# A change to a kernel

A Trainium2 kernel in raw Bass. Each change is traced through the code before it is run; then its result is given, and at the end why.

## The inputs

From the reference program:

~~~python
D_MODEL = 1024
BATCH = 1
SEQ = 512
DEPTH = 1
GRID_W = 64
CTX_LEN = 256
RET_HEADS = 4
RET_QK_DIM = 128
RET_V_DIM = 256
RET_CHUNK = 128
ROPE_THETA = 10000.0
RET_QK_W = RET_HEADS * RET_QK_DIM
RET_V_W = RET_HEADS * RET_V_DIM
SGU_GROUPS = 4
SGU_CHUNK = 128
SGU_WIDTH = 1024
N_EXPERTS = 16
EC_CAPACITY_FACTOR = 2
D_EXPERT = 1024
LN_EPS = 1e-6
DEEPNORM_ALPHA = (2.0 * DEPTH) ** 0.25
DEEPNORM_BETA = (8.0 * DEPTH) ** -0.25
IN_WIDTHS = (RET_QK_W, RET_QK_W, RET_V_W, RET_V_W, SGU_WIDTH, SGU_WIDTH, D_MODEL, D_MODEL)
IN_OFFSETS = tuple(sum(IN_WIDTHS[:i + 1]) for i in range(len(IN_WIDTHS) - 1))
D_IN = sum(IN_WIDTHS)
kernel_name = "hybrid_retention_sgu_ecmoe_dit"
~~~

The reference program's inputs, by name, type and shape:

~~~text
x: float32 [1, 512, 1024]
c: float32 [1, 1024]
ctx: float32 [1, 256, 1024]
c_ctx: float32 [1024]
w_ada: float32 [1, 1024, 6144]
b_ada: float32 [1, 6144]
w_in: float32 [1, 1024, 7168]
b_in: float32 [1, 7168]
ret_decay_f: float32 [1, 4]
ret_decay_b: float32 [1, 4]
ret_gn_w: float32 [1, 1024]
ret_gn_b: float32 [1, 1024]
sgu_ln_w: float32 [1, 1024]
sgu_ln_b: float32 [1, 1024]
sgu_w: float32 [1, 4, 128, 128]
sgu_b: float32 [1, 4, 128]
w_pa: float32 [1, 1024, 1024]
w_pb: float32 [1, 1024, 1024]
w_o: float32 [1, 1024, 1024]
b_o: float32 [1, 1024]
ln1_w: float32 [1, 1024]
ln1_b: float32 [1, 1024]
w_router: float32 [1, 1024, 16]
b_router: float32 [1, 16]
w_gate: float32 [1, 16, 1024, 1024]
w_up: float32 [1, 16, 1024, 1024]
w_down: float32 [1, 16, 1024, 1024]
ln2_w: float32 [1, 1024]
ln2_b: float32 [1, 1024]
~~~

## The kernel

This version passes the check below. Parts that the changes do not touch are left out, as marked.

~~~python
from contextlib import ExitStack
import numpy as np
import concourse.bass as bass
from concourse import mybir
F32 = mybir.dt.float32
F32R = mybir.dt.float32r
ALU = mybir.AluOpType
ACT = mybir.ActivationFunctionType
AX_X = mybir.AxisListType.X
P = 128
BANKS = 8
BANK = 512
# ... lines 13 to 17 left out
CAPACITY_FACTOR = 2
# ... lines 19 to 22 left out
class Jobs:
    def __init__(self):
        self.number, self.bank, self.drainer = {}, {}, {}
        self.names, self.turn = [], 0
    def add(self, name, drainer, bank=None, banks=BANKS):
        if bank is None:
            bank = self.turn % banks
            self.turn = bank + 1
        self.number[name] = len(self.names) + 1
        self.bank[name], self.drainer[name] = bank, drainer
        self.names.append(name)
    def full(self, name):
# ... lines 35 to 53 left out
    both = np.stack([cos, cos], 2).reshape(seq, heads_dim)
# ... lines 55 to 58 left out
def mixer_and_experts(nc, t):
    x_d, ctx_d, out_d = t["x"], t["ctx"], t["out"]
    _, SEQ, D = x_d.shape
# ... lines 62 to 64 left out
    NE = t["w_gate"].shape[1]
    FE = t["w_gate"].shape[3]
    DK = 128
    DV = t["ret_gn_w"].shape[1] // HEADS
    QW, VW = HEADS * DK, HEADS * DV
    GROUPS = t["sgu_w"].shape[1]
    T, C, K = SEQ // P, CTX // P, D // P
    CAP = CAPACITY_FACTOR * SEQ // NE
    PAIRS = NE // 2
    CHUNKS = 12
    assert (T, C, K, CAP, QW, VW, FE) == (4, 2, 8, 64, 512, 1024, 1024)
    OFF_Q, OFF_K, OFF_V = 0, QW, 2 * QW
# ... lines 77 to 93 left out
    J.add("cols", "act", banks=7)
    for i in range(T + C):
        for h in range(2):
            J.add(("xT", i, h), "act", banks=7)
# ... lines 98 to 162 left out
    with ExitStack() as ctx:
# ... lines 164 to 172 left out
        def sem(name):
            return ctx.enter_context(nc.semaphore(name))
        ps = ctx.enter_context(nc.psum_tensor("banks", [P, BANKS, BANK], F32))
        ident_slots = small("ident_slots", [P, P + 64 + 4])
        ident = ident_slots[:, 0:P]
# ... lines 178 to 262 left out
        xa = at(96, "xa", [P, T, D])
# ... lines 264 to 274 left out
        RING = 8
        ring_at = (64, 80, 128, 48, 168, 184, 144, 112)
        ring = [at(kib, f"ring{n}", [P, 2, 2, FE]) for n, kib in enumerate(ring_at)]
        sel = at(24, "sel", [P, T, P], F32R)
        sel_t = at(26, "sel_t", [P, SEQ], F32R)
# ... lines 280 to 283 left out
        ye_hi = at(160, "ye_hi", [P, D], F32R)
        xs = at(200, "xs", [P, K, P])
        hid_t = at(200, "hid_t", [P, K, P])
        ye_lo = at(200, "ye_lo", [P, D], F32R)
        ln2_rows = at(64, "ln2_rows", [P, 2, D])
        raw_landed = [sem(f"raw_landed{i}") for i in range(RAW)]
        ring_landed = [sem(f"ring_landed{i}") for i in range(RING)]
# ... lines 291 to 313 left out
        var_ready = sem("var_ready")
        rstd_ready = sem("rstd_ready")
        eps_added = sem("eps_added")
        x_normed = sem("x_normed")
        raw_scaled = sem("raw_scaled")
        ada_used = sem("ada_used")
        c_spread = sem("c_spread")
        h_made = sem("h_made")
        h_split = sem("h_split")
        hi_made = sem("hi_made")
        lo_made = sem("lo_made")
        half_used = sem("half_used")
        exp_in = sem("exp_in")
        exp_out = sem("exp_out")
        masks_made = sem("masks_made")
        roped = sem("roped")
        kz_made = sem("kz_made")
        q_made = sem("q_made")
        o_normed = sem("o_normed")
        ret_made = sem("ret_made")
        gated = sem("gated")
        gelu_done = sem("gelu_done")
        vs_scaled = sem("vs_scaled")
        vs_made = sem("vs_made")
        sgu_made = sem("sgu_made")
        y_made = sem("y_made")
        rows_summed = sem("rows_summed")
        w_applied = sem("w_applied")
        b_applied = sem("b_applied")
        nmr_made = sem("nmr_made")
        normed = sem("normed")
        h2_copied = sem("h2_copied")
        acc_scaled = sem("acc_scaled")
        h2_split = sem("h2_split")
        out_ready = sem("out_ready")
        last_ready = sem("last_ready")
        dve_step = sem("dve_step")
        act_step = sem("act_step")
        chunk_used = sem("chunk_used")
        pair_full = sem("pair_full")
        pair_act = sem("pair_act")
# ... lines 355 to 360 stand in the diff
        def wait_drained(eng, job):
            eng.wait_ge(drained_by[J.drainer[job]], J.drained(job))
        def bank(job):
            return ps[:, J.bank[job], :]
        def last_job(g):
            return (g, T + C - 1) if g in WITH_CTX else (g, 3)
        def wait_raw(eng, use):
            n = raw_at[use]
            eng.wait_ge(raw_landed[n % RAW], 16 * (n // RAW + 1))
        def raw_slot(use):
            return raw[:, raw_at[use] % RAW, :]
        OUT_USES = [(g, half) for g in ("wo0", "wo1") for half in range(2)]
        def wait_scaled(eng, use):
            if use in OUT_USES:
                eng.wait_ge(raw_scaled, OUT_USES.index(use) + 1)
        def parts(gi, half):
            return 4 * (half + 1) if gi == 0 else K + 2 * (gi - 1) + half + 1
        def wait_weights_free(eng, gi, half):
            if gi == 0:
                return
            if half == 0:
                eng.wait_ge(half_used, gi)
            else:
                wait_full(eng, last_job(ORDER[gi - 1]))
        vec = nc.vector
        act_e = nc.scalar
        pool_e = nc.gpsimd
        block = ctx.enter_context(nc.Block())
        expert_w = [t[n].rearrange("l e (c k p) f -> (l e) c p k f", k=2, p=P) for n in ("w_gate", "w_up", "w_down")]
        VECTORS = ((0, t["c"][0]), (8, t["c_ctx"]), (16, t["b_ada"][0, 0:2 * D]), (32, t["b_in"][0, OFF_G:OFF_G + 2 * D]),
                   (48, t["b_in"][0, OFF_GA:OFF_GA + 2 * D]), (64, t["ret_gn_w"][0]), (72, t["ret_gn_b"][0]))
        def load_vectors(eng, vectors):
            for first, v in vectors:
                n = v.shape[0] // P
                eng.dma_start(vec_rows[first:first + n, :], v.rearrange("(r n) -> r n", n=P)).then_inc(vec_landed, 16)
        @block.sync
        def _(sp):
            w_ada = t["w_ada"][0]
            sp.dma_start(ident_slots[:, :], t["shape_table"][:, 0:P + 68]).then_inc(ident_landed, 16)
            load_vectors(sp, VECTORS[:4])
            for n, use in enumerate(raw_uses):
# ... lines 402 to 421 left out
            def load_chunk(i, c):
                pair, m = c // CHUNKS, c % CHUNKS
                for e in range(2):
                    sp.dma_start(ring[c % RING][:, e, :, :], expert_w[m // 4][4 * i + (2 * pair + e), m % 4])\
                        .then_inc(ring_landed[c % RING], 16)
            for c in range(2 * CHUNKS):
# ... lines 428 to 437 left out
                if c >= RING:
                    sp.wait_ge(chunk_used, c - RING + 1)
                load_chunk(0, c)
            with sp.Fori(1, PAIRS // 2) as i:
                for c in range(2 * CHUNKS):
                    sp.wait_ge(chunk_used, 2 * CHUNKS * i + (c - RING + 1))
                    load_chunk(i, c)
            sp.wait_ge(chunk_used, CHUNKS * PAIRS - RING + 1)
# ... lines 446 to 448 left out
            for i in range(T):
# ... lines 450 to 453 left out
                sp.dma_start(out_v[i], xa[:, i, :]).then_inc(stored, 16)
            sp.wait_ge(stored, 16 * T)
        @block.gpsimd
        def _(pool):
# ... lines 458 to 510 left out
            pool.dma_start(xa[:, :, :], x_d[0].rearrange("(t p) d -> p t d", p=P)).then_inc(xa_landed, 16)
# ... lines 512 to 518 left out
            def ln1_bias(i):
                pool.wait_ge(w_applied, i + 1)
                pool_e.tensor_tensor(xa[:, i, :], xa[:, i, :], ln_rows[:, 1, :], ALU.add).then_inc(b_applied, 1)
# ... lines 522 to 534 left out
            for i in range(T):
                rsqrt(l_rstd[:, 2 * T + i:2 * T + i + 1], l_moments[:, 2 * T + i, 1:2], 1)
                if i >= 1:
                    pool.wait_ge(w_applied, T - 1 + i)
                    pool_e.tensor_tensor(xa[:, i - 1, :], xa[:, i - 1, :], ln2_rows[:, 1, :], ALU.add)\
                        .then_inc(out_ready, 1)
        @block.scalar
        def _(act):
# ... lines 543 to 566 left out
            for k in range(K):
# ... lines 568 to 574 left out
                cut = slice((k % 4) * 512, (k % 4 + 1) * 512)
                act_e.activation(w_hi[:, k // 4, cut], raw_slot((ORDER[0], k // 4))[:, cut], ACT.Copy).then_inc(hi_made, 1)
# ... lines 577 to 591 left out
            def retention():
                def transposed(h):
                    for name, dst in (("qT", q_t), ("kT", k_t)):
                        wait_full(act, (name, h))
                        act_e.activation(dst[:, h % 2, :], bank((name, h)), ACT.Copy).then_inc(act_drained, 1)
# ... lines 597 to 667 left out
                if g == "u1":
                    for i in ROW_JOBS:
                        wait_full(act, ("row", i))
                        act_e.activation(mod_rows[:, i * 512:(i + 1) * 512], bank(("row", i)), ACT.Copy)\
                            .then_inc(act_drained, 1)
                    wait_full(act, "cols2")
                    act_e.activation(mod2[:, 0:8], bank("cols2")[:, 0:8], ACT.Copy)
                    act_e.activation(mod2[:, 8:16], bank("cols2")[:, 8:16], ACT.Copy, bias=1.0)\
                        .then_inc(act_drained, 1)
            def normalise(n, dst, src):
                act.wait_ge(nmr_made, LATE.index(n) + 1)
                act_e.activation(dst, src, ACT.Identity, scale=l_rstd[:, n:n + 1], bias=l_nmr[:, n:n + 1])\
                    .then_inc(normed, 1)
            def modulated(dst, src, k):
                return act_e.activation(dst, src, ACT.Identity, scale=mod2[:, 8 + k:9 + k], bias=mod2[:, k:k + 1])
            def router_operand(i):
                for h in range(2):
                    wait_full(act, ("h2T", i, h))
                    for k in range(4):
                        ins = modulated(h2_t[:, i % 2, 4 * h + k, :], bank(("h2T", i, h))[:, k * P:(k + 1) * P], 4 * h + k)
                    ins.then_inc(act_drained, 1)
            def router_logits(i):
                wait_full(act, ("lg", i))
                act_e.activation(logits_t[:, i * P:(i + 1) * P], bank(("lg", i))[0:NE, 0:P], ACT.Identity,
                                 bias=b_router[:, :]).then_inc(act_drained, 1)
            act.wait_ge(router_landed, 32)
            wait_drained(act, "cols2")
            for i in range(T + 2):
                if i < T:
                    normalise(2 * i, xa[:, i, :], xa[:, i, :])
                if i >= 2:
                    router_logits(i - 2)
                if 1 <= i <= T:
                    normalise(2 * i - 1, h2[:, i - 1, :], xa[:, i - 1, :])
                    router_operand(i - 1)
            wait_drained(act, "lgT")
            act_e.activation(logits[:, :, :], logits[:, :, :], ACT.Exp).then_inc(exp_out, 1)
            wait_full(act, "affT")
            act_e.activation(aff_t[:, :], bank("affT")[0:NE, :], ACT.Copy).then_inc(act_drained, 1)
            for i in range(T):
                act_e.activation(h2_hi[:, i, :], h2[:, i, :], ACT.Copy).then_inc(h2_copied, 1)
# ... lines 709 to 715 stand in the diff
                        .then_inc(pair_act, 1)
                act.wait_ge(pair_full, full + 3)
                for k in range(4):
                    ins = modulated(xs[:, k, :], ps[:, 2, k * P:(k + 1) * P], k)
                ins.then_inc(pair_act, 1)
                act.wait_ge(pair_full, full + 5)
                act_e.activation(sel_t[:, :], ps[:, 6, :], ACT.Copy).then_inc(pair_act, 1)
                act.wait_ge(chunk_used, 24 * i + (12 * pair + 4))
                for h in range(2):
                    act_e.activation(silu_s[:, h * 512:(h + 1) * 512], ps[:, h, :], ACT.Silu).then_inc(pair_act, 1)
                for h in range(2):
                    act.wait_ge(pair_full, full + (7 + h))
# ... lines 728 to 741 stand in the diff
            def step(ins):
                steps[0] += 1
                ins.then_inc(dve_step, 1)
                dve.wait_ge(dve_step, steps[0])
            def moments_of(src, st, mo):
                n = src.shape[1] // 512 or 1
                for j in range(n):
                    ins = vec.bn_stats(st[:, j, :] if n > 1 else st, src[:, j * 512:(j + 1) * 512])
                step(ins)
                vec.bn_aggr(mo, st.rearrange("p a b -> p (a b)") if n > 1 else st).then_inc(var_ready, 1)
            groups_of_var = [0]
            def normalise(dst, src, mo, rs):
                groups_of_var[0] += 1
                dve.wait_ge(rstd_ready, groups_of_var[0])
                return vec.tensor_scalar(dst, src, mo[:, 0:1], rs, ALU.subtract, ALU.mult)
            wait_drained(dve, "cols")
            vec.tensor_copy(c_wide[:, :, :].rearrange("p k (x n) -> p k x n", x=2),
                            cols[:, 0:16].rearrange("p (x k) -> p k x", x=2).unsqueeze(3)
                            .broadcast_to([P, K, 2, 16])).then_inc(c_spread, 1)
            for i in range(T + C + 1):
                if i < T + C:
                    dve.wait_ge(x_landed[i], 16)
                    moments_of(x_in[:, i, :], stats[:, i, :, :], moments[:, i, :])
                if i >= 1:
                    normalise(x_in[:, i - 1, :], x_in[:, i - 1, :], moments[:, i - 1, :],
                              rstd[:, i - 1:i]).then_inc(x_normed, 1)
            def log_gammas():
                dve.wait_ge(decay_landed, 32)
                step(vec.tensor_scalar(decay_w[:, 2, :], decay[:, :], -1.0, None, ALU.mult))
                vec.tensor_tensor(decay_w[:, 0, :], decay[:, :], decay_w[:, 2, :], ALU.min).then_inc(exp_in, 1)
                dve.wait_ge(exp_out, 1)
                y, s, s2, q = (decay_w[:, j, :] for j in (1, 2, 3, 0))
                step(vec.tensor_scalar(s, y, 2.0, None, ALU.add))
                step(vec.reciprocal(s2, s))
                step(vec.tensor_tensor(s, y, s2, ALU.mult))
                step(vec.tensor_tensor(s2, s, s, ALU.mult))
                step(vec.tensor_scalar(q, s2, 1.0 / 17.0, None, ALU.mult))
                for n in (15, 13, 11, 9, 7, 5, 3):
                    step(vec.scalar_tensor_tensor(q, q, 1.0 / n, s2, ALU.add, ALU.mult))
                step(vec.scalar_tensor_tensor(q, q, 1.0, s, ALU.add, ALU.mult))
                step(vec.tensor_scalar(s, decay[:, :], 0.0, None, ALU.min))
                step(vec.scalar_tensor_tensor(log_gamma[:, :], q, -2.0, s, ALU.mult, ALU.add))
# ... lines 784 to 789 left out
                for j, s in enumerate((2, 0, 1, 3)):
                    step(vec.tensor_scalar(zeta_ctx[:, j, :], zeta[:, s, :], float(DK) ** -0.5, None, ALU.mult))
            def masks():
# ... lines 793 to 796 left out
                step(vec.tensor_tensor(mask[:, :, :], mask[:, :, :], tri_f, ALU.mult))
                step(vec.tensor_tensor(back, back, tri_b, ALU.mult))
                vec.tensor_tensor(mask[:, :, :], mask[:, :, :], back, ALU.add).then_inc(masks_made, 1)
            wait_full(dve, "mod")
            step(vec.tensor_tensor(mod[:, :, :].rearrange("p (j b) x -> p b j x", b=4),
# ... lines 802 to 812 left out
            def split(hi, lo, src):
                step(vec.tensor_copy(hi, src))
                return vec.tensor_tensor(lo, src, hi, ALU.subtract)
            for k in range(K):
                dve.wait_ge(h_made, 2 * k + 2)
                vec.tensor_copy(h_hi[:, k, :], h_tmp[:, k % 2, 0:SEQ])
                step(vec.tensor_copy(hc_hi[:, k, :], h_tmp[:, k % 2, SEQ:]))
# ... lines 820 to 822 left out
                cut = slice((k % 4) * 512, (k % 4 + 1) * 512)
# ... lines 824 to 826 left out
                vec.tensor_tensor(w_lo[:, k // 4, cut], raw_slot((ORDER[0], k // 4))[:, cut], w_hi[:, k // 4, cut],
                                  ALU.subtract).then_inc(lo_made, 1)
            def add_bias(g):
                dve.wait_ge(b_row_landed, 16)
                for j in range(T + (C if g in WITH_CTX else 0)):
                    if g == "k":
                        dst = k_s[:, j, :] if j < T else kc_s[:, j - T, :]
                        row = b_row[:, OFF_K:OFF_K + QW]
                    elif g == "q":
                        dst, row = q_s[:, j, :], b_row[:, OFF_Q:OFF_Q + QW]
                    else:
                        lo = 512 * int(g[1])
                        dst = v_s[:, j, lo:lo + 512] if j < T else vc_s[:, j - T, lo:lo + 512]
                        row = b_row[:, OFF_V + lo:OFF_V + lo + 512]
                    wait_full(dve, (g, j))
                    vec.tensor_tensor(dst, bank((g, j)), row, ALU.add).then_inc(dve_drained, 1)
            def turn(z, which, g):
                dve.wait_ge(rope_landed, 16)
                wait_drained(dve, last_job(g))
                for i in range(T):
# ... lines 847 to 856 left out
                    step(vec.tensor_tensor(rope_tmp[:, 0, :].rearrange("p (h d) -> p h d", h=HEADS), x, c, ALU.mult))
                    vec.tensor_tensor(z[:, i, :], rope_tmp[:, 0, :], rope_tmp[:, 1, :], ALU.add).then_inc(roped, 1)
            def weigh_keys(h):
                cut = slice(h * DK, (h + 1) * DK)
# ... lines 861 to 863 left out
                vec.tensor_scalar(kz[:, h % 2, 0], k_s[:, 0:T - 1, cut], zeta[:, 0, h:h + 1], None, ALU.mult)
                vec.tensor_scalar(kz[:, h % 2, 1], k_s[:, 1:T, cut], zeta[:, 1, h:h + 1], None, ALU.mult)
                for s in range(2):
                    for i in range(C):
                        ins = vec.tensor_scalar(kcz[:, h % 2, s, i], kc_s[:, i, cut],
                                                zeta_ctx[:, 2 * s + i, h:h + 1], None, ALU.mult)
                ins.then_inc(kz_made, 1)
            def retention():
                def weigh_queries(h):
                    wait_drained(dve, ("qT", h))
                    q = q_t[:, h % 2, :].rearrange("p (n l) -> p n l", n=T)
                    for s, dst in ((0, q_f), (1, q_b)):
                        ins = vec.tensor_tensor(dst[:, h % 2, :].rearrange("p (n l) -> p n l", n=T), q,
# ... lines 877 to 901 left out
            def o_moments_made():
# ... lines 903 to 906 left out
                step(ins)
# ... lines 908 to 920 left out
            def gated_retention(c):
# ... lines 922 to 928 left out
                step(vec.tensor_tensor(prod[:, c % 2, :], prod[:, c % 2, :], g_t[:, c, :], ALU.mult))
# ... lines 930 to 953 left out
            def vs_normalised():
                for i in range(T + 1):
# ... lines 956 to 958 left out
                    if i >= 1:
                        v = vs_s[:, i - 1, :]
                        step(normalise(v, v, v_moments[:, i - 1, :], v_rstd[:, i - 1:i]))
                        vec.tensor_tensor(v, v, vs_rows[:, 1, :], ALU.mult).then_inc(vs_scaled, 1)
            def gated_spatial(c):
# ... lines 964 to 974 left out
                step(vec.tensor_tensor(prod[:, c % 2, :], prod[:, c % 2, :], u_t[:, c % 4, :], ALU.mult))
                split(s_hi[:, c, :], s_lo[:, c, :], prod[:, c % 2, :]).then_inc(sgu_made, 1)
            def mixed(half):
                for j in range(4):
# ... lines 979 to 983 left out
                    step(vec.tensor_tensor(prod[:, c % 2, :], pb_s[:, j, :], gate_s[:, c % 2, :], ALU.mult))
                    step(vec.tensor_tensor(prod[:, c % 2, :], prod[:, c % 2, :], ya[:, c, :], ALU.add))
# ... lines 986 to 988 left out
            def residual():
                dve.wait_ge(b_o_landed, 16)
                wait_drained(dve, "cols2")
                step(vec.tensor_tensor(b_o[:, :], b_o[:, :], mod_rows[:, 0:D], ALU.mult))
                dve.wait_ge(xa_landed, 16)
                for i in range(T):
                    ins = vec.scalar_tensor_tensor(xa[:, i, :], xa[:, i, :], ALPHA, b_o[:, :], ALU.mult, ALU.add)
                step(ins)
            def mixed_out(g, i):
                half = int(g[-1])
                cut = slice(half * 512, (half + 1) * 512)
                wait_full(dve, (g, i))
                vec.tensor_tensor(xa[:, i, cut], xa[:, i, cut], bank((g, i)), ALU.add).then_inc(dve_drained, 1)
                wait_drained(dve, (g, i))
                ins = vec.bn_stats(l_stats[:, 2 * i, half, :], xa[:, i, cut])
                if half:
                    step(ins)
                    vec.bn_aggr(l_moments[:, 2 * i, :], l_stats[:, 2 * i].rearrange("p a b -> p (a b)"))\
                        .then_inc(var_ready, 1)
            def ln_stats(n, src):
                moments_of(src, l_stats[:, n, :, :], l_moments[:, n, :])
# ... lines 1010 to 1014 left out
            def ln1_scaled(i):
                dve.wait_ge(ln1_landed, 32)
                dve.wait_ge(normed, LATE.index(2 * i) + 1)
                ins = vec.tensor_tensor(xa[:, i, :], xa[:, i, :], ln_rows[:, 0, :], ALU.mult)
                if i < T - 1:
                    ins.then_inc(w_applied, 1)
                else:
                    step(ins)
                    step(vec.tensor_tensor(xa[:, i, :], xa[:, i, :], ln_rows[:, 1, :], ALU.add))
# ... lines 1024 to 1059 left out
                if g in ("u0", "u1"):
                    for c in range(4 * int(g[1]), 4 * int(g[1]) + 4):
                        gated_spatial(c)
                if g == "wo0":
                    for i in range(T):
                        mixed_out(g, i)
            for i in range(T + 1):
                if i < T:
                    mixed_out("wo1", i)
                if 1 <= i < T:
                    dve.wait_ge(b_applied, i)
                if i >= 1:
                    ln_stats(2 * i - 1, xa[:, i - 1, :])
                if i < T:
                    ln_bias(2 * i)
                if i >= 1:
                    ln_bias(2 * i - 1)
                if i < T:
                    ln1_scaled(i)
            wait_full(dve, "lgT")
            lg = bank("lgT")[:, 0:T * NE].rearrange("p (t e) -> p t e", t=T)
            step(vec.tensor_reduce(soft[:, 0, :], lg, AX_X, ALU.max))
            vec.tensor_tensor(logits[:, :, :], lg, soft[:, 0, :].unsqueeze(2).broadcast_to([P, T, NE]),
                              ALU.subtract).then_inc(dve_drained, 1)
            dve.wait_ge(exp_out, 3 + 4 * HEADS)
            step(vec.tensor_reduce(soft[:, 1, :], logits[:, :, :], AX_X, ALU.add))
            step(vec.reciprocal(soft[:, 2, :], soft[:, 1, :]))
            vec.tensor_tensor(aff[:, :, :], logits[:, :, :], soft[:, 2, :].unsqueeze(2).broadcast_to([P, T, NE]),
                              ALU.mult).then_inc(exp_in, 1)
            wait_drained(dve, "affT")
            for n in range(CAP // 8):
                src = aff_t if n == 0 else work
                step(vec.max(top8[:, n % 2, :], src[:, :]))
                step(vec.match_replace(work[:, :], top8[:, n % 2, :], src[:, :], -1.0))
            step(vec.tensor_scalar(picked[:, :], work[:, :], 0.0, None, ALU.is_lt))
            step(vec.tensor_tensor_scan(rank[:, :], picked[:, :], picked[:, :], 0.0, ALU.add, ALU.max))
            step(vec.tensor_tensor(rank[:, :], rank[:, :], picked[:, :], ALU.mult))
            vec.tensor_scalar(rank[:, :], rank[:, :], -1.0, None, ALU.add).then_inc(exp_in, 1)
            wait_full(dve, "posT")
            vec.tensor_copy(pos_t[:, :, :], bank("posT")[:, 0:T * NE].rearrange("p (t e) -> p t e", t=T))\
                .then_inc(dve_drained, 1)
# ... lines 1101 to 1107 stand in the diff
                                  ALU.is_equal).then_inc(pair_dve, 1)
                dve.wait_ge(pair_full, full + 4)
                for k in range(4, 8):
                    ins = vec.tensor_scalar(xs[:, k, :], ps[:, 3, (k - 4) * P:(k - 3) * P], mod2[:, 8 + k:9 + k],
                                            mod2[:, k:k + 1], ALU.mult, ALU.add)
                ins.then_inc(pair_dve, 1)
                dve.wait_ge(pair_full, full + 6)
                dve.wait_ge(pair_dve, own + 1)
                vec.tensor_copy(gate_col[0:CAP, :], ps[0:CAP, 7, 0:1])
                vec.tensor_copy(gate_col[CAP:P, :], ps[CAP:P, 7, 1:2]).then_inc(pair_dve, 1)
                dve.wait_ge(chunk_used, 24 * i + (12 * pair + 8))
                for h in range(2):
# ... lines 1120 to 1146 stand in the diff
            def ln2_scaled(i):
                dve.wait_ge(normed, 2 * T + i + 1)
# ... lines 1149 to 1162 stand in the diff
            vec.tensor_tensor(xa[:, T - 1, :], xa[:, T - 1, :], ln2_rows[:, 1, :], ALU.add).then_inc(last_ready, 1)
        @block.tensor
        def _(pe):
            mm, flip = nc.tensor.matmul, nc.tensor.transpose
            def begin(job):
                if J.before(job):
                    wait_drained(pe, J.before(job))
            pe.wait_ge(ident_landed, 16)
            pe.wait_ge(vec_landed, 16 * len(VECTORS))
            pe.wait_ge(silu_c, 1)
            begin("cols")
            flip(bank("cols")[:, 0:80], vec_rows[:, :], ident[0:80, 0:80]).then_inc(bank_full, 1)
            wait_drained(pe, "cols")
            pe.wait_ge(c_spread, 1)
            def modulation(k):
                wait_raw(pe, ("ada", k))
                w = raw_slot(("ada", k))
                for c in range(4):
                    ins = mm(bank("modrow")[32 * c:32 * c + 32, :], c_wide[:, k, :], w[:, c * 512:(c + 1) * 512],
                             start=(k == 0), stop=(k == K - 1))
                ins.then_inc(ada_used, 1)
            pe.wait_ge(set_up, 2)
            for i in range(T + C):
                pe.wait_ge(x_normed, i + 1)
                for h in range(2):
                    begin(("xT", i, h))
                    for k in range(4):
                        ins = flip(bank(("xT", i, h))[:, k * P:(k + 1) * P],
                                   x_in[:, i, (4 * h + k) * P:(4 * h + k + 1) * P], ident)
                    ins.then_inc(bank_full, 1)
                modulation(i)
            for k in range(T + C, K):
                modulation(k)
            pe.wait_ge(ada_used, K)
            pe.nop().then_inc(bank_full, 1)
            begin("mod")
            wait_drained(pe, "modrow")
            for c in range(4):
                ins = flip(bank("mod")[:, c * P:(c + 1) * P], mod_t[:, c * P:(c + 1) * P], ident)
            ins.then_inc(bank_full, 1)
            def product(job, a_hi, a_lo, b_hi, b_lo, first, last):
                o = bank(job)
                mm(o, a_hi, b_hi, start=first, stop=False)
                mm(o, a_hi, b_lo, start=False, stop=False)
                return mm(o, a_lo, b_hi, start=False, stop=last)
            def group(g, hi, lo, ready=None):
                gi = number_of[g]
                jobs = [(g, j) for j in range(4 + (C if g in WITH_CTX else 0))]
                for half in range(2):
                    if gi:
                        pe.wait_ge(lo_made, parts(gi, half))
                    for kk in range(4):
                        k = 4 * half + kk
                        if gi == 0:
                            pe.wait_ge(lo_made, k + 1)
                        if ready:
                            ready(k)
                        w = [x[:, half, kk * 512:(kk + 1) * 512] for x in (w_hi, w_lo)]
                        for j, job in enumerate(jobs):
                            if k == 0:
                                begin(job)
                            cut = slice(j * P, (j + 1) * P)
                            if g in WIDE:
                                ins = product(job, w[0][:, cut], w[1][:, cut], hi[:, k, :], lo[:, k, :],
                                              k == 0, k == K - 1)
                            elif j < T:
                                ins = product(job, hi[:, k, cut], lo[:, k, cut], w[0], w[1], k == 0, k == K - 1)
                            else:
                                cut = slice((j - T) * P, (j - T + 1) * P)
                                ins = product(job, hc_hi[:, k, cut], hc_lo[:, k, cut], w[0], w[1],
# ... lines 1233 to 1244 left out
            def turn_heads(h):
                for name, src in (("qT", q_s), ("kT", k_s)):
                    begin((name, h))
                    for n in range(T):
                        ins = flip(bank((name, h))[:, n * P:(n + 1) * P], src[:, n, h * DK:(h + 1) * DK], ident)
                    ins.then_inc(bank_full, 1)
            def states(h):
                pe.wait_ge(kz_made, h + 1)
                wait_drained(pe, ("v1", T + C - 1))
                cut = slice(h * DV, (h + 1) * DV)
                begin(("kv0", h))
                for s in range(2):
                    for i in range(C):
                        ins = mm(bank(("kv0", h))[:, s * DV:(s + 1) * DV], kcz[:, h % 2, s, i, :], vc_s[:, i, cut],
                                 start=(i == 0), stop=(i == C - 1))
                ins.then_inc(bank_full, 1)
                for j in range(T - 1):
                    begin(("kv", h, j))
                    o = bank(("kv", h, j))
                    mm(o[:, 0:DV], kz[:, h % 2, 0, j, :], v_s[:, j, cut], start=True, stop=True)
                    mm(o[:, DV:2 * DV], kz[:, h % 2, 1, T - 2 - j, :], v_s[:, T - 1 - j, cut],
# ... lines 1266 to 1268 left out
                for n in range(T):
                    cut = slice(n * P, (n + 1) * P)
                    ins = mm(bank(("sc", h))[:, cut], k_t[:, h % 2, cut], q_t[:, h % 2, cut], start=True, stop=True)
                ins.then_inc(bank_full, 1)
            def outputs(h):
                wait_drained(pe, ("sc", h))
                pe.wait_ge(q_made, h + 1)
                for j in range(2):
                    begin(("o", h, j))
                    for n in (2 * j, 2 * j + 1):
                        o = bank(("o", h, j))[:, (n % 2) * DV:(n % 2 + 1) * DV]
                        cut = slice(n * P, (n + 1) * P)
                        mm(o, sm[:, h % 2, cut], v_s[:, n, h * DV:(h + 1) * DV], start=True, stop=False)
                        mm(o, q_f[:, h % 2, cut], state[:, 0, n, :], start=False, stop=False)
                        ins = mm(o, q_b[:, h % 2, cut], state[:, 1, T - 1 - n, :], start=False, stop=True)
# ... lines 1284 to 1292 left out
            for half in range(2):
                group(f"g{half}", h_hi, h_lo)
                pe.wait_ge(o_normed, 1)
                for c in range(4 * half, 4 * half + 4):
                    begin(("oT", c))
                    for n in range(T):
                        ins = flip(bank(("oT", c))[:, n * P:(n + 1) * P], o_s[:, n, c * P:(c + 1) * P], ident)
# ... lines 1300 to 1308 left out
            for g in range(GROUPS):
                ins = flip(bank("swT")[:, g * P:(g + 1) * P], sw_in[:, g, :], ident)
# ... lines 1311 to 1313 left out
            for half in range(2):
# ... lines 1315 to 1318 left out
                for c in range(4 * half, 4 * half + 4):
                    begin(("sp", c))
                    for n in range(T):
                        ins = mm(bank(("sp", c))[:, n * P:(n + 1) * P], vs_s[:, n, c * P:(c + 1) * P],
# ... lines 1323 to 1327 left out
            for i in ROW_JOBS:
                begin(("row", i))
                mm(bank(("row", i)), ones[:, :], mod_rows[:, i * 512:(i + 1) * 512], start=True, stop=True)\
                    .then_inc(bank_full, 1)
            begin("cols2")
            for k in range(16):
                ins = mm(bank("cols2")[:, k:k + 1], mod_rows[:, D + k * P:D + (k + 1) * P], ones[:, 0:1],
# ... lines 1335 to 1342 left out
            def out_tile(g, j, half):
                cut = slice(j * P, (j + 1) * P)
                for k in range(4 * half, 4 * half + 4):
                    w = [x[:, half, (k % 4) * 512:(k % 4 + 1) * 512] for x in (w_hi, w_lo)]
                    ins = product((g, j), y_hi[:, k, cut], y_lo[:, k, cut], w[0], w[1], k == 0, k == K - 1)
# ... lines 1348 to 1356 left out
            for k in range(4, K):
                y_ready(k)
            for j in range(T):
                out_tile("wo0", j, 1).then_inc(bank_full, 1)
            pe.wait_ge(lo_made, parts(number_of["wo1"], 0))
            for j, half in ((0, 0), (1, 0), (0, 1), (1, 1), (2, 0), (2, 1), (3, 0), (3, 1)):
                if half == 0:
                    begin(("wo1", j))
                    out_tile("wo1", j, 0)
                else:
                    pe.wait_ge(lo_made, parts(number_of["wo1"], 1))
                    out_tile("wo1", j, 1).then_inc(bank_full, 1)
            pe.wait_ge(router_landed, 32)
            for i in range(T):
                pe.wait_ge(normed, LATE.index(2 * i + 1) + 1)
                for h in range(2):
                    begin(("h2T", i, h))
                    for k in range(4):
                        ins = flip(bank(("h2T", i, h))[:, k * P:(k + 1) * P],
                                   h2[:, i, (4 * h + k) * P:(4 * h + k + 1) * P], ident)
                    ins.then_inc(bank_full, 1)
                begin(("lg", i))
                for k in range(K):
                    if k % 4 == 0:
                        wait_drained(pe, ("h2T", i, k // 4))
                    ins = mm(bank(("lg", i))[0:NE, 0:P], w_router[:, k, :], h2_t[:, i % 2, k, :],
                             start=(k == 0), stop=(k == K - 1))
                ins.then_inc(bank_full, 1)
            begin("lgT")
            for i in range(T):
                wait_drained(pe, ("lg", i))
                ins = flip(bank("lgT")[:, i * NE:(i + 1) * NE], logits_t[:, i * P:(i + 1) * P], ident[0:NE, 0:NE])
            ins.then_inc(bank_full, 1)
            begin("affT")
            pe.wait_ge(exp_in, 3)
            for i in range(T):
                ins = mm(bank("affT")[0:NE, i * P:(i + 1) * P], aff[:, i, :], ident, start=True, stop=True)
            ins.then_inc(bank_full, 1)
            begin("posT")
            pe.wait_ge(exp_in, 4)
            for i in range(T):
# ... lines 1398 to 1404 stand in the diff
                    for n in range(T):
                        for part in (h2_hi, h2_lo):
                            ins = mm(ps[:, 4 + h, :], sel[:, n, :], part[:, n, h * 512:(h + 1) * 512],
                                     start=(n == 0 and part is h2_hi), stop=(n == T - 1 and part is h2_lo))
                    ins.then_inc(pair_full, 1)
                for h in range(2):
                    pe.wait_ge(pair_act, act_side + (1 + h))
                    for k in range(4 * h, 4 * h + 4):
                        ins = flip(ps[:, 2 + h, (k % 4) * P:(k % 4 + 1) * P], x_rows[:, k * P:(k + 1) * P], ident)
                    ins.then_inc(pair_full, 1)
                for n in range(T):
                    ins = flip(ps[:, 6, n * P:(n + 1) * P], sel[:, n, :].bitcast(F32), ident)
                ins.then_inc(pair_full, 1)
                for n in range(T):
                    ins = mm(ps[:, 7, 0:2], sel[:, n, :].bitcast(F32), aff[:, n, bass.ds(4 * i + 2 * pair, 2)],
                             start=(n == 0), stop=(n == T - 1))
                ins.then_inc(pair_full, 1)
                def expert_product(first_chunk, first_bank, operand, ready):
# ... lines 1423 to 1439 stand in the diff
                    else:
                        pe.wait_ge(pair_dve, dve_side + 2)
                def hid_ready(half):
                    pe.wait_ge(pair_act, act_side + (7 + half))
                expert_product(0, 0, xs, tokens_ready)
                expert_product(4, 2, xs, tokens_ready)
                for h in range(2):
                    pe.wait_ge(pair_dve, dve_side + (4 + h))
                    for k in range(4 * h, 4 * h + 4):
# ... lines 1449 to 1468 stand in the diff
def kernel(**inputs):
    import concourse.bacc as _bacc
    from concourse.bass_utils import run_bass_kernel_spmd as _run
    nc = _bacc.Bacc("TRN2", target_bir_lowering=False, num_devices=1)
    arrays, tensors = {}, {}
    for name in _INS:
        a = np.ascontiguousarray(inputs[name])
        arrays[f"in_{name}"] = a
        tensors[name] = nc.dram_tensor(f"in_{name}", a.shape, mybir.dt.from_np(a.dtype), kind="ExternalInput").ap()
    seq, d_model = inputs["x"].shape[1:]
    shape_table, rope = shape_constants(seq, 128)
    for name, a in (("shape_table", shape_table), ("rope", rope)):
        arrays[f"in_{name}"] = a
        tensors[name] = nc.dram_tensor(f"in_{name}", a.shape, F32, kind="ExternalInput").ap()
    tensors["out"] = nc.dram_tensor("out_0", (1, seq, d_model), F32, kind="ExternalOutput").ap()
    mixer_and_experts(nc, tensors)
    r = _run(nc, [arrays], core_ids=[0])
    return r.results[0]["out_0"]
~~~

## The check

Each version is built for the chip and then run in the instruction-level simulator with its race detector on. The run must end, and the outputs must be finite and agree with the reference within bounds. A version can fail by a data race, a semaphore race, a deadlock, NaN or inf, wrong values, a read of memory that it has not written, or a refusal by the build. The simulator fills memory that was never written with NaN and refuses most reads of bytes that still belong to an earlier tile.

## Change 1, to the kernel above

~~~diff
--- before.py
+++ after.py
@@ -355,6 +355,11 @@
         pair_dve = sem("pair_dve")
         LATE = [0] + [n for i in range(1, T) for n in (2 * i, 2 * i - 1)] + [2 * T - 1] + [2 * T + i for i in range(T)]
         SCATTER_BANK = (0, 1, 2, 3, 4, 5, 0, 1)
+        LAST_BANK = (0, 1, 2, 3, 4, 5, 6, 7)
+        def last_sum(i):
+            if i == T - 1:
+                return xa[:, i, :]
+            return ps[:, LAST_BANK[2 * i]:LAST_BANK[2 * i] + 2, :].rearrange("p b n -> p (b n)")
         drained_by = {"act": act_drained, "dve": dve_drained}
         def wait_full(eng, job):
             eng.wait_ge(bank_full, J.full(job))
@@ -709,7 +714,7 @@
             for i in range(T):
                 act_e.activation(xa[:, i, :], xa[:, i, :], ACT.Copy, scale=ALPHA).then_inc(acc_scaled, 1)
             def pair_of_experts(i, pair):
-                full, dve_side = 32 * i + 16 * pair, 34 * i + 17 * pair
+                full, dve_side = 34 * i + 17 * pair, 34 * i + 17 * pair
                 for h in range(2):
                     act.wait_ge(pair_full, full + (1 + h))
                     act_e.activation(x_rows[:, h * 512:(h + 1) * 512], ps[:, 4 + h, :], ACT.Copy)\
@@ -728,14 +733,14 @@
                     act_e.activation(hid_t[:, 4 * h:4 * h + 4, :], ps[:, 4 + h, :].rearrange("p (k n) -> p k n", k=4),
                                      ACT.Copy).then_inc(pair_act, 1)
                 for h in range(2):
-                    act.wait_ge(pair_dve, dve_side + (6 + h))
+                    act.wait_ge(pair_dve, dve_side + (6 + 2 * h))
                     act_e.activation(ye_hi[:, h * 512:(h + 1) * 512], ye[:, h * 512:(h + 1) * 512], ACT.Copy)\
                         .then_inc(pair_act, 1)
             with act.Fori(0, PAIRS // 2) as i:
                 pair_of_experts(i, 0)
                 pair_of_experts(i, 1)
             for i in range(T):
-                normalise(2 * T + i, xa[:, i, :], xa[:, i, :])
+                normalise(2 * T + i, xa[:, i, :], last_sum(i))
         @block.vector
         def _(dve):
             steps = [0]
@@ -1101,7 +1106,7 @@
             wait_drained(dve, "posT")
             dve.wait_ge(acc_scaled, T)
             def expert_outputs(i, pair):
-                full, own, act_side = 32 * i + 16 * pair, 34 * i + 17 * pair, 20 * i + 10 * pair
+                full, own, act_side = 34 * i + 17 * pair, 34 * i + 17 * pair, 20 * i + 10 * pair
                 vec.tensor_tensor(sel[:, :, :].rearrange("p t (j s) -> p t j s", j=2),
                                   slot_ramp.unsqueeze(1).unsqueeze(1).broadcast_to([P, T, 2, CAP]),
                                   pos_t[:, :, bass.ds(4 * i + 2 * pair, 2)].unsqueeze(3).broadcast_to([P, T, 2, CAP]),
@@ -1120,27 +1125,28 @@
                     dve.wait_ge(pair_act, act_side + (5 + h))
                     vec.tensor_tensor(hid[:, h * 512:(h + 1) * 512], ps[:, 2 + h, :],
                                       silu_s[:, h * 512:(h + 1) * 512], ALU.mult).then_inc(pair_dve, 1)
-                dve.wait_ge(chunk_used, 24 * i + (12 * pair + 12))
                 dve.wait_ge(pair_dve, own + 5)
                 for h in range(2):
+                    if h == 0:
+                        dve.wait_ge(pair_full, full + 9)
+                    else:
+                        dve.wait_ge(chunk_used, 24 * i + (12 * pair + 12))
                     cut = slice(h * 512, (h + 1) * 512)
                     vec.scalar_tensor_tensor(ye[:, cut], ps[:, 6 + h, :], gate_col[:, 0:1],
                                              mod_rows[:, 3 * D + h * 512:3 * D + (h + 1) * 512],
                                              ALU.mult, ALU.mult).then_inc(pair_dve, 1)
-                for h in range(2):
-                    cut = slice(h * 512, (h + 1) * 512)
                     dve.wait_ge(pair_act, act_side + (9 + h))
                     vec.tensor_tensor(ye_lo[:, cut], ye[:, cut], ye_hi[:, cut], ALU.subtract).then_inc(pair_dve, 1)
-            def add_outputs(i, pair, s):
+            def add_outputs(i, pair, s, banks):
                 dst = xa[:, s // 2, (s % 2) * 512:(s % 2 + 1) * 512]
-                dve.wait_ge(pair_full, 32 * i + (16 * pair + 9 + s))
-                vec.tensor_tensor(dst, dst, ps[:, SCATTER_BANK[s], :], ALU.add).then_inc(pair_dve, 1)
+                dve.wait_ge(pair_full, 34 * i + (17 * pair + 10 + s))
+                return vec.tensor_tensor(dst, dst, ps[:, banks[s], :], ALU.add)
             def two_pairs(i, last):
                 for pair in range(2):
                     expert_outputs(i, pair)
                     if not (last and pair):
                         for s in range(8):
-                            add_outputs(i, pair, s)
+                            add_outputs(i, pair, s, SCATTER_BANK).then_inc(pair_dve, 1)
             with dve.Fori(0, PAIRS // 2 - 1) as i:
                 two_pairs(i, False)
             two_pairs(PAIRS // 2 - 1, True)
@@ -1149,14 +1155,15 @@
                 return vec.tensor_tensor(xa[:, i, :], xa[:, i, :], ln2_rows[:, 0, :], ALU.mult)
             dve.wait_ge(ln2_landed, 32)
             for i in range(T + 1):
-                if i < T:
+                if i == T - 1:
                     for h in range(2):
-                        add_outputs(PAIRS // 2 - 1, 1, 2 * i + h)
-                    dve.wait_ge(pair_dve, 17 * (PAIRS - 1) + 9 + 2 * (i + 1))
+                        ins = add_outputs(PAIRS // 2 - 1, 1, 2 * i + h, LAST_BANK)
+                    step(ins)
                 if i >= 1:
                     ln_bias(2 * T + i - 1)
                 if i < T:
-                    ln_stats(2 * T + i, xa[:, i, :])
+                    dve.wait_ge(pair_full, 17 * (PAIRS - 1) + 10 + 2 * i + 1)
+                    ln_stats(2 * T + i, last_sum(i))
                 if 1 <= i < T:
                     ln2_scaled(i - 1).then_inc(w_applied, 1)
             step(ln2_scaled(T - 1))
@@ -1398,7 +1405,7 @@
                 ins = flip(bank("posT")[:, i * NE:(i + 1) * NE], rank[:, i * P:(i + 1) * P], ident[0:NE, 0:NE])
             ins.then_inc(bank_full, 1)
             pe.wait_ge(h2_split, T)
-            def pair_of_experts(i, pair):
+            def pair_of_experts(i, pair, last=False):
                 dve_side, act_side = 34 * i + 17 * pair, 20 * i + 10 * pair
                 pe.wait_ge(pair_dve, dve_side + 1)
                 for h in range(2):
@@ -1423,17 +1430,26 @@
                     for c in range(first_chunk, first_chunk + 4):
                         g = CHUNKS * pair + c
                         pe.wait_ge(ring_landed[g % RING], 96 * i + 32 * (g // RING + 1))
-                        for kk in range(2):
+                        if c % 2 == 0:
+                            ready(c % 4 // 2)
+                        order = [(kk, f) for kk in range(2) for f in range(2)]
+                        if c == CHUNKS - 1:
+                            order = [(kk, f) for f in range(2) for kk in range(2)]
+                        for kk, f in order:
                             k = 2 * (c % 4) + kk
-                            if k % 4 == 0:
-                                ready(k // 4)
-                            for f in range(2):
-                                for e in range(2):
-                                    ins = mm(ps[e * CAP:(e + 1) * CAP, first_bank + f, :],
-                                             operand[:, k, e * CAP:(e + 1) * CAP],
-                                             ring[g % RING][:, e, kk, f * 512:(f + 1) * 512],
-                                             start=(k == 0), stop=(k == K - 1))
+                            for e in range(2):
+                                ins = mm(ps[e * CAP:(e + 1) * CAP, first_bank + f, :],
+                                         operand[:, k, e * CAP:(e + 1) * CAP],
+                                         ring[g % RING][:, e, kk, f * 512:(f + 1) * 512],
+                                         start=(k == 0), stop=(k == K - 1))
+                            if c == CHUNKS - 1 and (kk, f) == (1, 0):
+                                ins.then_inc(pair_full, 1)
                         ins.then_inc(chunk_used, 1)
+                        if last and c == CHUNKS - 4:
+                            ready(1)
+                            for s in range(6):
+                                mm(ps[:, LAST_BANK[s], :], ident, xa[:, s // 2, (s % 2) * 512:(s % 2 + 1) * 512],
+                                   start=True, stop=False)
                 def tokens_ready(half):
                     if half == 0:
                         pe.wait_ge(pair_act, act_side + 3)
@@ -1449,20 +1465,23 @@
                         ins = flip(ps[:, 4 + h, (k % 4) * P:(k % 4 + 1) * P], hid[:, k * P:(k + 1) * P], ident)
                     ins.then_inc(pair_full, 1)
                 expert_product(8, 6, hid_t, hid_ready)
-                pe.wait_ge(pair_dve, dve_side + 8)
+                pe.wait_ge(pair_dve, dve_side + 7)
                 for s in range(8):
                     n, h = s // 2, s % 2
                     if s == 1:
                         pe.wait_ge(pair_dve, dve_side + 9)
-                    if s >= 6:
+                    if s >= 6 and not last:
                         pe.wait_ge(pair_dve, dve_side + (10 + s - 6))
-                    mm(ps[:, SCATTER_BANK[s], :], sel_t[:, n * P:(n + 1) * P], ye_hi[:, h * 512:(h + 1) * 512],
-                       start=True, stop=False)
-                    mm(ps[:, SCATTER_BANK[s], :], sel_t[:, n * P:(n + 1) * P], ye_lo[:, h * 512:(h + 1) * 512],
+                    to = ps[:, (LAST_BANK if last else SCATTER_BANK)[s], :]
+                    mm(to, sel_t[:, n * P:(n + 1) * P], ye_hi[:, h * 512:(h + 1) * 512],
+                       start=not (last and s < 6), stop=False)
+                    mm(to, sel_t[:, n * P:(n + 1) * P], ye_lo[:, h * 512:(h + 1) * 512],
                        start=False, stop=True).then_inc(pair_full, 1)
-            with pe.Fori(0, PAIRS // 2) as i:
+            with pe.Fori(0, PAIRS // 2 - 1) as i:
                 pair_of_experts(i, 0)
                 pair_of_experts(i, 1)
+            pair_of_experts(PAIRS // 2 - 1, 0)
+            pair_of_experts(PAIRS // 2 - 1, 1, last=True)
 _INS = ["x", "c", "ctx", "c_ctx", "w_ada", "b_ada", "w_in", "b_in", "ret_decay_f", "ret_decay_b", "ret_gn_w",
         "ret_gn_b", "sgu_ln_w", "sgu_ln_b", "sgu_w", "sgu_b", "w_pa", "w_pb", "w_o", "b_o", "ln1_w", "ln1_b",
         "w_router", "b_router", "w_gate", "w_up", "w_down", "ln2_w", "ln2_b"]
~~~

### Trace

1. The hunks in order.
 - New `LAST_BANK` and `last_sum(i)`: a two-bank PSUM view for i = 0..2, `xa[:, 3, :]` for i = 3.
 - ACT: `full` base 32/16 becomes 34/17. The `ye_hi` wait becomes `dve_side + (6 + 2 * h)`. The final `normalise` reads `last_sum(i)`.
 - DVE: new `full` base; `ye`/`ye_lo` interleave by half, with half 0 gated by `pair_full` +9; `add_outputs` takes banks and returns the instruction.
 - DVE tail: adds only for tile 3, and stats on `last_sum(i)`.
 - PE: new `ready` placement; chunk 11 order with one extra `pair_full`; identity matmuls of `xa` into banks 0..5 after chunk 8 of the last pair; scatter waits and start flags; last two pairs peeled from the loop.

2. `pair_full` per pair: x rows 2, transposes 2, `sel` flips 1, gate 1, hid flips 2, making 8. The new increment at chunk 11, (kk, f) = (1, 0), is the ninth. Eight scatters give 10..17. So 17 per pair, 34 per trip. ACT's +1, +2, +3, +5, +7, +8 and DVE's +4, +6 keep their events. Pair 7 has base 119: its scatters raise the count to 129..136. `add_outputs(3, 1, s)` waits 102 + 17 + 10 + s, and the stats wait 17·7 + 10 + 2i + 1 = 130, 132, 134, 136. These match s = 2i + 1.

3. `pair_dve` per pair: `sel` 1, `xs` 2, `gate_col` 3, `hid` 4 and 5, `ye` half 0 = 6, `ye_lo` half 0 = 7, `ye` half 1 = 8, `ye_lo` half 1 = 9, adds 10..17. ACT waits 6 and 8. PE waits 7 before s = 0 and 9 before s = 1, then 10 and 11 before reusing banks 0 and 1. In pair 7 the adds no longer increment, so the value stops at 119 + 9 = 128. The last pair skips the +10/+11 waits through `not last`, and the old tail wait is gone. No printed wait asks for more than 128.

4. Can the interleave deadlock? DVE waits +9, which PE raises with no help from DVE after its `hid` counts 4 and 5. DVE makes `ye` half 0, ACT copies and raises `pair_act` 9, DVE makes `ye_lo`. Then DVE waits `chunk_used` 12, which PE raises before its own wait for 7. ACT's second copy follows count 8. No cycle remains.

5. `ye_lo`, `hid_t` and `xs` all sit at 200 KiB. Does the earlier `ye_lo[:, 0:512]` overwrite `hid_t` still being read? Half 0 covers columns 0..511, the bytes of `hid_t` k = 0..3. After (1, 0) of chunk 11, PE still has f = 1 with k = 6 and 7, columns 768..1023. Blocks k = 0..3 were read in chunks 8 and 9. The Trainium skill's TensorE page says MATMULs start and complete in program order, so count +9 covers those reads. Half 1 touches k = 4..7 and waits `chunk_used` 12, so the early half is disjoint from what remains live.

6. Is bank 6 complete at +9? Chunk 11's order is f = 0 with kk 0, 1, then f = 1. The increment sits on the e = 1 matmul of (1, 0), which issues last for bank 6. DVE then reads bank 6 while PE writes bank 7. `ye` half 1 reads bank 7 while scatter 0 writes bank 0. Different banks do not collide. The location of `ye` is in left-out lines; among the printed names, PE at this moment reads only `hid_t` k = 6, 7 and the chunk's ring slot.

7. Scatter 0 starts at count 7: it reads `sel_t` (`pair_act` 4, covered by PE's wait for 8), `ye_hi` half 0 (ACT 9, which DVE waited for) and `ye_lo` half 0. ACT and DVE may still write half 1, columns 512..1023, which scatter 1 reads only after 9. Count 9 also covers DVE's read of bank 7, so scatters 6 and 7 may write banks 6 and 7 in the last pair.

8. `ready`: formerly at k = 0 and 4. Now c % 4 = 0 gives `ready(0)`, c % 4 = 2 gives `ready(1)`: chunks 0, 4, 8 and 2, 6, 10. Same k boundaries. In the other chunks the (kk, f) order is unchanged, and the chunk 11 order has no k = 0, so no start flag moves.

9. Identity matmuls: after chunk 8, `ready(1)` waits `pair_act` +8. Banks 4 and 5 were read by ACT at 7 and 8. Banks 0 and 1 were read by Silu at 5 and 6. Banks 2 and 3 were read by DVE for `hid` at `pair_dve` 4 and 5, awaited before the hid flips. All six are free. Could `ready(1)` hang? Its hid flips were issued before this product, so ACT proceeds.

10. Are the `xa` bytes final? Pair 6's eight adds raise `pair_dve` to 17·7 = 119; pair 7 begins with a PE wait for 120. Tiles 0..2 therefore hold every earlier contribution. Operands are SBUF F32 `ident` [128, 128] and F32 [128, 512]: one bank of output, legal. `ident.T @ xa` reproduces the tile.

11. Does the accumulation survive? Start=True clears bits in its own bank only, by the Trainium skill's PSUM page. Chunks 9..11 write banks 6 and 7. Scatters s < 6 use start=False onto set bits in all four quadrants, so they add; s = 6, 7 start anew. Both scatter writes use all 128 partitions. The accumulator holds fp32 even though one group combines F32 and F32R inputs. Tile 3 is added on DVE from banks 6 and 7.

12. Tail: `last_sum(i)` is [128, 1024], so `bn_stats` splits into two 512-column bank reads. ACT reads two adjacent banks, and ScalarE may read PSUM. For i = 0 DVE reads banks 0, 1 at 130 while PE writes bank 2 onward. In trip 1 `ln_bias(2T)` releases ACT onto banks 0, 1 as DVE reads 2, 3. In trip 3 DVE reads 6, 7 while ACT reads at most 2, 3; then ACT reads 4, 5 while DVE is on `xa[:, 3, :]`. No bank is shared concurrently.

13. ACT writes `xa[:, i, :]` after `nmr_made`, which follows stats on completed scatters, hence after PE's identity read of that tile. Tile 3's two adds end in `step`, so its stats read landed bytes. `ln2_scaled` still waits `normed`. `var_ready` and `w_applied` counts do not change.

14. Peeled loop: trips 0..2, then i = 3 as an integer. `bass.ds(12, 2)` and `bass.ds(14, 2)` stay within 16 experts; ring waits 96·3 + 32·(g // 8 + 1) match the loads. DVE already passes an integer there.

15. The riskiest access is `ye_lo[:, 0:512]` over live `hid_t`, closed by `k = 2 * (c % 4) + kk`, which leaves only k = 6, 7. Next comes the identity seed, closed by `ready(1)` and the wait for 120. Counts balance everywhere printed. The forecast is a pass; residual risk lies in left-out lines and a builder objection to mixed input types in one group.

Verdict before the run: it passes the check (chance of passing: 88 in 100).

### Result

The version passed the check.

## Why change 1 passed

A near version failed with a data race:

~~~text
PsumBankConflict: PSUM bank conflict (core 0): PE WRITE(banks) and the earlier Activation READ(banks) both use PSUM bank 5, partitions 0-31, and nothing orders them: the earlier instruction is Activation instruction #343 and engine PE is only synchronized with Activation instructions through #342.
Prior Instruction I-1303 : ACT Activation wait:S[pair_full]>=R[Activation_tmp_1300] out=[dt.float32@hid_t_161_set+512:[[1024, 128], [1, 512]]] in=[dt.float32@banks_set+2560:[[4096, 128], [1, 512]], 0, 1, 0] func=ActivationFunctionType.Copy  update:S[pair_act]++1
[cut]
~~~

From that version to this one:

~~~diff
--- before.py
+++ after.py
@@ -1437,14 +1437,15 @@
                             order = [(kk, f) for f in range(2) for kk in range(2)]
                         for kk, f in order:
-                                k = 2 * (c % 4) + kk
-                                for e in range(2):
-                                    ins = mm(ps[e * CAP:(e + 1) * CAP, first_bank + f, :],
-                                             operand[:, k, e * CAP:(e + 1) * CAP],
-                                             ring[g % RING][:, e, kk, f * 512:(f + 1) * 512],
-                                             start=(k == 0), stop=(k == K - 1))
-                                if c == CHUNKS - 1 and (kk, f) == (1, 0):
-                                    ins.then_inc(pair_full, 1)
+                            k = 2 * (c % 4) + kk
+                            for e in range(2):
+                                ins = mm(ps[e * CAP:(e + 1) * CAP, first_bank + f, :],
+                                         operand[:, k, e * CAP:(e + 1) * CAP],
+                                         ring[g % RING][:, e, kk, f * 512:(f + 1) * 512],
+                                         start=(k == 0), stop=(k == K - 1))
+                            if c == CHUNKS - 1 and (kk, f) == (1, 0):
+                                ins.then_inc(pair_full, 1)
                         ins.then_inc(chunk_used, 1)
                         if last and c == CHUNKS - 4:
+                            ready(1)
                             for s in range(6):
                                 mm(ps[:, LAST_BANK[s], :], ident, xa[:, s // 2, (s % 2) * 512:(s % 2 + 1) * 512],
~~~

The place where the near version broke is the seed of the last pair: `mm(ps[:, LAST_BANK[s], :], ident, ...)` over `range(6)` writes banks 0 to 5 right after chunk 8. Banks 4 and 5 had just held the transposed hidden rows, which ACT copies out with `act_e.activation(hid_t[:, 4 * h:4 * h + 4, :], ps[:, 4 + h, :]...`.

The `ready(0)` of chunk 8 makes PE wait only for `pair_act` at `act_side + 7`, so it covers bank 4. The `ready(1)` ahead of the seed waits for `act_side + 8`, here 70 + 8 = 78, and so covers bank 5.

The near version differs, apart from indentation, only by lacking that line. Its message names the ACT read with `banks_set+2560`, which is 5 · 512 and so bank 5, and the output `hid_t_161_set+512`, the h = 1 copy. PE was synchronized through #342, one instruction short of #343.

Banks 0 to 3 were already free: Silu read banks 0 and 1 before DVE made `hid`, and PE awaited DVE's reads of banks 2 and 3 before the hid flips. The message supplies the rule that two engines on one bank and the same partitions need an order; the Trainium skill's PSUM page says the same per bank and quadrant.

The trace in hindsight. The forecast was right. Step 9 decided it: it names ACT's read of bank 5 at `pair_act` 8 and the `ready(1)` wait, the pair in the near version's message. Step 15 ranked the `ye_lo` overlap above this seed; no run shows a failure there. 

Steps 12 and 13 lean on `ln_bias`, whose lines are left out. Step 6 leaves the place of `ye` open and step 15 a builder objection to mixed input types; the pass settles both for build and simulator, while a chip run is not run.

To carry over. When a change starts a PSUM accumulation early in banks that another engine has been emptying, match each bank with its last reader and check that the wait before the first write counts that reader, not the one before it.
